# A change to a kernel

A Trainium2 kernel in raw Bass. Each change is traced through the code before it is run; then its result is given, and at the end why.

## The inputs

From the reference program:

~~~python
D_MODEL = 1024
BATCH = 1
SEQ = 256
DEPTH = 2
CHUNK = 64
Q_BLOCK = 128
ROPE_BASE = 10000.0
EPS = 1e-6
MLA_HEADS = 8
MLA_NOPE = 64
MLA_ROPE = 32
MLA_V = 64
MLA_Q_LORA = 256
MLA_KV_LORA = 128
FOX_HEADS = 8
FOX_DIM = 64
RET_HEADS = 4
RET_QK = 256
RET_V = 512
N_GROUPS = 4
EXPERTS_PER_GROUP = 8
N_EXPERTS = N_GROUPS * EXPERTS_PER_GROUP
TOP_K = 2
D_EXPERT = 512
MOE_BLOCK = 128
N_EVEN = (DEPTH + 1) // 2
N_ODD = DEPTH // 2
EVEN_IN = MLA_Q_LORA + MLA_KV_LORA + MLA_ROPE + 3 * FOX_HEADS * FOX_DIM + FOX_HEADS
EVEN_MIX = MLA_HEADS * MLA_V + FOX_HEADS * FOX_DIM
ODD_IN = 2 * RET_HEADS * RET_QK + 2 * RET_HEADS * RET_V
ODD_MIX = RET_HEADS * RET_V
kernel_name = 'hybrid_mla_fox_retention_hmoe'
_drawn_inputs = setup_inputs
def setup_inputs(seed: int = 0) -> dict:
    key = jax.random.key(seed)
    ks = jax.random.split(key, 24)
    nrm = lambda k, shape, fan_in: jax.random.normal(k, shape, jnp.float32) * (fan_in ** -0.5)
    gain = lambda k, shape: 1.0 + 0.02 * jax.random.normal(k, shape, jnp.float32)
    return {
        'x': jax.random.normal(ks[0], (BATCH, SEQ, D_MODEL), jnp.float32),
        'ln_mix_e': gain(ks[1], (N_EVEN, D_MODEL)),
        'w_in_e': nrm(ks[2], (N_EVEN, D_MODEL, EVEN_IN), D_MODEL),
        'ln_q_e': gain(ks[3], (N_EVEN, MLA_Q_LORA)),
        'w_uq_e': nrm(ks[4], (N_EVEN, MLA_Q_LORA, MLA_HEADS * (MLA_NOPE + MLA_ROPE)), MLA_Q_LORA),
        'ln_kv_e': gain(ks[5], (N_EVEN, MLA_KV_LORA)),
        'w_ukv_e': nrm(ks[6], (N_EVEN, MLA_KV_LORA, MLA_HEADS * (MLA_NOPE + MLA_V)), MLA_KV_LORA),
        'b_f_e': 3.0 + 0.5 * jax.random.normal(ks[7], (N_EVEN, FOX_HEADS), jnp.float32),
        'w_out_e': nrm(ks[8], (N_EVEN, EVEN_MIX, D_MODEL), EVEN_MIX),
        'ln_mix_o': gain(ks[9], (N_ODD, D_MODEL)),
        'w_in_o': nrm(ks[10], (N_ODD, D_MODEL, ODD_IN), D_MODEL),
        'w_out_o': nrm(ks[11], (N_ODD, ODD_MIX, D_MODEL), ODD_MIX),
        'ln_ffn': gain(ks[12], (DEPTH, D_MODEL)),
        'w_rg': nrm(ks[13], (DEPTH, D_MODEL, N_GROUPS), D_MODEL),
        'b_rg': 0.01 * jax.random.normal(ks[14], (DEPTH, N_GROUPS), jnp.float32),
        'w_re': nrm(ks[15], (DEPTH, D_MODEL, N_EXPERTS), D_MODEL),
        'b_re': 0.01 * jax.random.normal(ks[16], (DEPTH, N_EXPERTS), jnp.float32),
        'w_gate': nrm(ks[17], (DEPTH, N_EXPERTS, D_MODEL, D_EXPERT), D_MODEL),
        'w_up': nrm(ks[18], (DEPTH, N_EXPERTS, D_MODEL, D_EXPERT), D_MODEL),
        'w_down': nrm(ks[19], (DEPTH, N_EXPERTS, D_EXPERT, D_MODEL), D_EXPERT),
        'ln_f': gain(ks[20], (D_MODEL,)),
    }
def setup_inputs(seed=0):
    import zlib
    import numpy as np
    out = dict(_drawn_inputs(seed))
    spreads = {}
    factors = {'ln_q_e': 3.503, 'ln_f': 8.715, 'b_rg': 3.245, 'b_re': 3.544}
    for name, (base, spread) in spreads.items():
        noise = np.random.default_rng([zlib.crc32(name.encode()), seed]).standard_normal(out[name].shape)
        drawn = base * np.exp(spread * noise) if base else spread * noise
        out[name] = __import__('jax').numpy.asarray(drawn.astype(out[name].dtype))
    for name, factor in factors.items():
        out[name] = (out[name] * factor).astype(out[name].dtype)
    return out
~~~

## The kernel

This version passes the check below. Parts that the changes do not touch are left out, as marked.

~~~python
import concourse.bass as bass
from concourse import mybir
from contextlib import ExitStack
import numpy as np
F32 = mybir.dt.float32
F32R = mybir.dt.float32r
I32 = mybir.dt.int32
ACT = mybir.ActivationFunctionType
ALU = mybir.AluOpType
AX = mybir.AxisListType
P = 128
SEQ = 256
TC = SEQ // P
D = 1024
DC = D // P
EPS = 1e-6
Q_LORA, KV_LORA, ROPE, NOPE, VD = 256, 128, 32, 64, 64
HEADS = 8
QK = NOPE + ROPE
# ... lines 20 to 23 left out
RH, RQK, RV = 4, 256, 512
GROUPS, PER, EXPERTS, DE = 4, 8, 32, 512
NR = GROUPS + EXPERTS
# ... lines 27 to 32 left out
DEEP = 4
BIG = 1e30
# ... lines 35 to 37 left out
for _n, _w in (("ident", 128), ("tri", 128), ("mla", 384), ("fox", 384), ("cos", 32), ("sin", 32),
               ("iota", 32), ("arg4", 4), ("arg8", 8), ("more", ROUNDS - 1), ("pick", 8)):
    CONSTS[_n] = (_at, _at + _w)
# ... lines 41 to 46 stand in the diff
    def done(self, name):
        assert self.names[self.next] == name, (name, self.names[self.next])
        self.next += 1
        return 1
    def at(self, name):
        return self.names.index(name) + 1
# ... lines 53 to 86 left out
def build(nc, x_in, ln_mix_e, w_in_e, ln_q_e, w_uq_e, ln_kv_e, w_ukv_e, b_f_e, w_out_e,
          ln_mix_o, w_in_o, w_out_o, ln_ffn, w_rg, b_rg, w_re, b_re, w_gate, w_up, w_down,
          ln_f, consts, consts_odd, out):
    ctx = ExitStack()
    with ctx:
        def sb(name, shape, dt=F32):
            return ctx.enter_context(nc.sbuf_tensor(name, shape, dt))
        def sem(name):
            return ctx.enter_context(nc.semaphore(name))
        base = (nc.sbuf_base + 31) // 32 * 32
        ring = sb("ring", [P, RING, UNIT])
        x = sb("x", [P, TC, D])
# ... lines 99 to 108 stand in the diff
        class Cut:
            def __init__(self, base):
# ... lines 111 to 131 left out
        cut = Cut(small)
        wr = cut(2 * DC * NR, "p (l c n) -> p l c n", l=2, c=DC)
        br = cut(2 * NR, "p (l n) -> p l n", l=2)
        ones = cut(1)
# ... lines 136 to 141 stand in the diff
        std = cut(2)
# ... lines 143 to 148 stand in the diff
        logf = cut(16, "p (c h) -> p c h", c=TC)
        cum = cut(16, "p (c h) -> p c h", c=TC)
        mx = cut(2 * DEEP, "p (b c) -> p b c", b=DEEP)
        nmx = cut(2 * DEEP, "p (b c) -> p b c", b=DEEP)
        sm = cut(2 * DEEP, "p (b c) -> p b c", b=DEEP)
        rsm = cut(2 * DEEP, "p (b c) -> p b c", b=DEEP)
# ... lines 155 to 165 stand in the diff
        zc = spare(TC * ZC, "p (c n) -> p c n", c=TC)
        lnqkv = spare(Q_LORA + KV_LORA)
# ... lines 168 to 183 left out
        cut = Cut(arena)
# ... lines 185 to 196 left out
        cut = Cut(arena)
        asg = cut(TC * EXPERTS, "p (c g j) -> p c g j", c=TC, g=GROUPS)
        gates = cut(TC * EXPERTS, "p (c e) -> p c e", c=TC)
        place = cut(TC * EXPERTS, "p (c e) -> p c e", c=TC)
# ... lines 201 to 206 stand in the diff
        hidT = cut(P, "p (k s) -> p k s", k=4)
# ... lines 208 to 214 stand in the diff
        first_gain_in = sem("first_gain_loaded")
        gain_in = [sem(f"gain{b}_loaded") for b in range(2)]
# ... lines 217 to 228 left out
        pe_s = sem("pe_steps")
        act_s = sem("act_steps")
        dve_s = sem("dve_steps")
# ... lines 232 to 244 left out
        odd_drained = [sem(f"odd_bank{b}_drained") for b in range(4)]
# ... lines 246 to 264 stand in the diff
            att_pe += [f"T{a}"] + ([f"S{a + 3}"] if a < 13 else []) + ([f"O{a - 1}"] if a else [])
        att_pe += ["O15"]
        router_pe = lambda l: [f"lg{l}", f"rk{l}"]
        PE = Steps(N["mix0"]["pe"] + ["Z0", "Z1", "QF0", "QF1", "KF0", "KF1", "VF0", "VF1", "CU", "CT", "CQ", "CK",
                                      "QA0", "QB0", "QA1", "QB1", "KN0", "KN1", "KN2", "KN3", "VM0", "VM1",
                                      "QT0", "QT1", "QT2", "QT3"] + att_pe + ["OUT0:0", "OUT0:1"]
                   + N["ffn0"]["pe"] + router_pe(0) + N["mix1"]["pe"] + N["ffn1"]["pe"] + router_pe(1))
        att_act = []
        for a in range(16):
# ... lines 274 to 279 stand in the diff
                  + N["fin"]["act"])
        att_dve = []
        for a in range(16):
            att_dve += [f"s{a}", f"m{a}"] + ([f"r{a - 1}"] if a else []) + ([f"oh{a // 2 - 2}", f"o{a // 2 - 2}"] if a % 2 == 0 and a > 2 else [])
# ... lines 284 to 291 stand in the diff
        def tall(s):
            return ring[:, s, :].rearrange("p (c n) -> p c n", c=4)
        z_w = ring[:, 0, 0:DC * ZC].rearrange("p (c n) -> p c n", c=DC)
# ... lines 295 to 316 left out
        def wide_of(s, n):
            return s[:, :, None].broadcast_to([P, TC, n])
        def four(v):
            return v[:, :, None, :].broadcast_to([P, TC, GROUPS, PER])
        def group_of(v):
            return v[:, :, :, None].broadcast_to([P, TC, GROUPS, PER])
# ... lines 323 to 328 left out
        def _(sp):
# ... lines 330 to 383 left out
            def load_odd(i, j):
# ... lines 385 to 393 left out
                else:
                    first = 2 * RH * RQK + (RH * RV if kind == "g" else 0)
                    sp.dma_start(wide(s), wi[:, :, bass.ds(h * RV + first, RV)]).then_inc(odd_here[s], 16)
            for j in range(4):
                sp.wait_ge(moe_used[0], n0 * (GROUPS * BODY_UNITS) + (j + 1))
# ... lines 399 to 402 left out
            for j in range(RING):
                sp.wait_ge(odd_used, 2 + RING + j - 3)
                load_odd(1, j)
                if j == 0:
                    sp.wait_ge(moe_used[0], n0 * (GROUPS * BODY_UNITS) + RING)
# ... lines 408 to 414 left out
            for c in range(TC):
                sp.wait_ge(dve_s, V.at(f"fin:xn{c}"))
# ... lines 417 to 419 left out
        def _(pool):
# ... lines 421 to 425 left out
            pool.dma_start(gain[:, 1, :], bcast(ln_ffn[0:1, :], D)).then_inc(gain_in[1], 16)
            stage_g = ring[:, 0, DC * ZC:DC * (ZC + 2 * GROUPS)].rearrange("p (l n) -> p l n", l=2)
            stage_e = ring[:, 0, DC * (ZC + 2 * GROUPS):DC * (ZC + 2 * NR)].rearrange("p (l n) -> p l n", l=2)
            pool.dma_start(br[:, 0, 0:GROUPS], bcast(b_rg[0:1, :], GROUPS)).then_inc(small_in, 16)
            pool.dma_start(br[:, 1, 0:GROUPS], bcast(b_rg[1:2, :], GROUPS)).then_inc(small_in, 16)
# ... lines 431 to 436 stand in the diff
                pool.dma_start(stage_e[:, l, :], w_re[l].rearrange("(p c) n -> p (c n)", c=DC)).then_inc(router_in, 16)
            pool.wait_ge(router_in, 64)
            for l in range(2):
                nc.gpsimd.tensor_copy(wr[:, l, :, 0:GROUPS], stage_g[:, l, :].rearrange("p (c n) -> p c n", c=DC)
                                      ).then_inc(ready, 1)
                nc.gpsimd.tensor_copy(wr[:, l, :, GROUPS:], stage_e[:, l, :].rearrange("p (c n) -> p c n", c=DC)
                                      ).then_inc(ready, 1)
            pool.wait_ge(dve_s, V.at("mix0:xn1"))
            pool.dma_start(gain[:, 0, :], bcast(ln_mix_o[0:1, :], D)).then_inc(gain_in[0], 16)
# ... lines 446 to 453 left out
            def link(ins):
                links[0] += 1
                ins.then_inc(chain_p, 1)
# ... lines 457 to 472 stand in the diff
            gating(0)
            pool.wait_ge(dve_s, V.at("mix1:xn1"))
            pool.dma_start(gain[:, 0, :], bcast(ln_f[None, :], D)).then_inc(gain_in[0], 16)
            gating(1)
        @block.tensor
        def _(pe):
            ident = C("ident")
            def transposed_norm(e):
                for c in range(TC):
                    pe.wait_ge(dve_s, V.at(f"{e}:xn{c}"))
                    for half in range(2):
# ... lines 484 to 486 left out
                        last.then_inc(pe_s, PE.done(f"{e}:xT{2 * c + half}"))
# ... lines 488 to 508 left out
            def x_all(k):
# ... lines 510 to 516 stand in the diff
                return exh[:, k, :], exl[:, k, :]
            def even_half(u):
                def half(i):
                    pe.wait_ge(even_low, split_before(u) + i + 1)
                return half
# ... lines 522 to 654 left out
                nc.tensor.matmul(ob[r:r + 64, P:SEQ], v[:, 1, h * 64:(h + 1) * 64], probT[:, a % 2, 256:384],
                                 start=False, stop=True).then_inc(pe_s, PE.done(f"O{a}"))
# ... lines 657 to 666 stand in the diff
                return split_project(acc[2 * c + hf][:, :],
                                     lambda k: tuple(o_[:, 4 * u + first + k, tok(c)] for o_ in (oh, ol)),
                                     lambda k: (hi[:, first + k, cols], lo[:, first + k, cols]),
                                     n=n, first=False, last_one=(u == 1 and first + n == 4))
# ... lines 671 to 713 left out
            def experts(l):
                m = M[l]
                e_ = f"ffn{l}"
                transposed_norm(e_)
                pe.wait_ge(ready, 5)
                for c in range(TC):
# ... lines 720 to 726 stand in the diff
                nc.tensor.matmul(wk[1][:, 32:64], C("tri"), a_[1], start=True, stop=False)
                nc.tensor.matmul(wk[1][:, 32:64], all_ones, a_[0], start=False, stop=True)
# ... lines 729 to 734 left out
                with pe.Fori(0, nr) as r:
                    with pe.Fori(0, GROUPS) as i:
# ... lines 737 to 739 left out
                        def combine(quad):
                            pe.wait_ge(m["y_copied"], (it * PER + 4 * quad) * 2 + 9)
                            pe.wait_ge(m["g_copied"], it * 2 + (quad + 2))
                            for c in range(TC):
                                for hf in range(2):
                                    last = nc.tensor.matmul(acc[2 * c + hf][:, :], gT[:, tok(c)],
# ... lines 746 to 751 stand in the diff
                            quad = e // 4
                            if e % 4 == 0:
                                pe.wait_ge(m["g_copied"], it * 2 + (quad + 1))
                                for half in range(2):
                                    b = wk[2 - half]
# ... lines 757 to 798 left out
                            pe.sem_inc(moe_used[l], 1)
# ... lines 800 to 808 stand in the diff
                def fill(name, hp):
# ... lines 810 to 818 left out
                def qk(hp, passed):
                    hi, lo, quarter = parts("qk", hp)
                    for j, name in enumerate("qk"):
                        b, f = fill(name, hp)
                        for m_ in range(2):
                            cols = slice(j * RQK + m_ * P, j * RQK + (m_ + 1) * P)
# ... lines 825 to 864 left out
                def out_proj(hp):
                    hi, lo, quarter = parts("wo", hp)
                    for c in range(TC):
                        pe.wait_ge(O["yT_done"], i * 4 + (2 * hp + c + 1))
                        for hf in range(2):
                            cols = slice(hf * 512, (hf + 1) * 512)
# ... lines 871 to 890 left out
        def _(act):
            links = [0]
            def link(ins):
                links[0] += 1
                ins.then_inc(chain_a, 1)
                act.wait_ge(chain_a, links[0])
            warmed = [0]
            def preload(function):
# ... lines 899 to 920 stand in the diff
                    nc.scalar.activation(xnT[:, 0:4, c * P:(c + 1) * P],
                                         wk[2 * c][:, :].rearrange("p (k t) -> p k t", k=4),
                                         ACT.Copy).then_inc(act_s, A.done(f"{e}:xT{2 * c}"))
            def high(u_slot, h_slot, n, first, done, pieces=2, which=None):
                for i in range(pieces) if which is None else (which,):
                    if i == 0:
                        first()
                    cols = slice(i * n // pieces, (i + 1) * n // pieces)
                    nc.scalar.activation(part[h_slot][:, cols], ring[:, u_slot, cols], ACT.Copy).then_inc(done, 1)
# ... lines 930 to 932 left out
            def high_xT(e):
                for b in range(4):
                    act.wait_ge(pe_s, PE.at(f"{e}:xT{b}"))
                    c, half = b // 2, b % 2
                    nc.scalar.activation(xh[:, 4 * half:4 * half + 4, c * P:(c + 1) * P],
                                         wk[b][:, :].rearrange("p (k t) -> p k t", k=4),
                                         ACT.Copy).then_inc(act_s, A.done(f"{e}:xh{b}"))
            act.wait_ge(ready, 1)
            preload(ACT.Sqrt)
            norm_stats("mix0", lambda c: act.wait_ge(x_in_sem[c], 16))
            drain_xT("mix0")
# ... lines 944 to 946 left out
            act.wait_ge(act_s, A.at("mix0:xT2"))
            act.wait_ge(dve_s, V.at("mix0:xT3"))
# ... lines 949 to 952 left out
            for c in range(TC):
                act.wait_ge(pe_s, PE.at(f"Z{c}"))
                nc.scalar.activation(zc[:, c, :], wk[c][:, 0:ZC], ACT.Copy).then_inc(act_s, A.done(f"Z{c}"))
            act.wait_ge(act_s, A.at("Z1"))
            for c in range(TC):
                nc.scalar.activation(cqT[:, c, :], zc[:, c, 0:Q_LORA], ACT.Square, accum_out=s4[:, 2 * c:2 * c + 1])
                last = nc.scalar.activation(probT[:, c, 0:KV_LORA], zc[:, c, Q_LORA:Q_LORA + KV_LORA], ACT.Square,
                                            accum_out=s4[:, 2 * c + 1:2 * c + 2])
# ... lines 961 to 991 left out
            nc.scalar.activation(k96T[64:96, :, :], wk[2][64:96, None, SEQ:2 * SEQ].broadcast_to([32, HEADS, SEQ]),
                                 ACT.Copy).then_inc(act_s, A.done("kpe"))
            banks = {"QA0": 3, "QB0": 0, "QA1": 1, "QB1": 3}
            for c in range(TC):
                for i, name in enumerate(("QA", "QB")):
                    act.wait_ge(pe_s, PE.at(f"{name}{c}"))
                    nc.scalar.activation(q_tok[:, c, i * 384:(i + 1) * 384], wk[banks[f"{name}{c}"]][:, 0:384], ACT.Copy,
                                         scale=QK ** -0.5).then_inc(act_s, A.done(f"{name}{c}"))
            for m_, b in ((0, 2), (2, 1)):
                act.wait_ge(pe_s, PE.at(f"KN{m_}"))
                nc.scalar.activation(k96T[0:64, 2 * m_:2 * m_ + 2, :], wk[b][0:64, :].rearrange("p (c t) -> p c t", c=2),
                                     ACT.Copy).then_inc(act_s, A.done(f"KN{m_}"))
            act.wait_ge(pe_s, PE.at("VM0"))
            nc.scalar.activation(vm[:, 0, :], wk[2][:, :], ACT.Copy).then_inc(act_s, A.done("VM0"))
            for m_, b in ((0, 1), (2, 2)):
                act.wait_ge(pe_s, PE.at(f"QT{m_}"))
                nc.scalar.activation(q96T[0:QK, 2 * m_:2 * m_ + 2, :], wk[b][0:QK, :].rearrange("p (c t) -> p c t", c=2),
                                     ACT.Copy).then_inc(act_s, A.done(f"QT{m_}"))
# ... lines 1010 to 1015 left out
            for a in range(16):
                act.wait_ge(dve_s, V.at(f"m{a}"))
                for c, lo, n in SEG:
                    last = nc.scalar.activation(prob[:, a % DEEP, lo:lo + n], prob[:, a % DEEP, lo:lo + n], ACT.Exp,
                                                bias=nmx[:, a % DEEP, c:c + 1], accum_out=sm[:, a % DEEP, c:c + 1])
# ... lines 1021 to 1026 left out
            drain_probT(14)
            drain_probT(15)
# ... lines 1029 to 1045 stand in the diff
                with act.Fori(0, nr) as r:
                    with act.Fori(0, GROUPS) as i:
                        it = r * GROUPS + i
                        for e in range(PER):
                            n_ = it * PER + e
# ... lines 1051 to 1068 left out
                return lambda c: act.wait_ge(m["combined0" if c == 0 else "combined"], nr * (GROUPS * 2) + c)
# ... lines 1070 to 1075 left out
            with act.Fori(0, RH // 2) as i:
# ... lines 1077 to 1093 left out
                def stats(hp):
# ... lines 1095 to 1099 left out
                    nc.scalar.activation(std, ms, ACT.Sqrt).then_inc(O["std_done"], 1)
# ... lines 1101 to 1105 left out
                def odd_high_of(j):
                    kind = ODD_ORDER[j][0]
                    h_slot, s_ = odd_parts(j)
                    def first():
# ... lines 1110 to 1133 left out
        def _(dve):
            links = [0]
            def link(ins):
                links[0] += 1
# ... lines 1138 to 1158 stand in the diff
                        dve.wait_ge(gain_loaded, 16 * loads)
# ... lines 1160 to 1172 stand in the diff
                    nc.vector.tensor_copy(xnT[:, 4:8, c * P:(c + 1) * P],
                                          wk[2 * c + 1][:, :].rearrange("p (k t) -> p k t", k=4)
                                          ).then_inc(dve_s, V.done(f"{e}:xT{2 * c + 1}"))
            def drain(dst, name, src):
                dve.wait_ge(pe_s, PE.at(name))
                nc.vector.tensor_copy(dst, src).then_inc(dve_s, V.done(name))
            def low(u_slot, h_slot, n, highs, done, pieces=2, which=None):
                for i in range(pieces) if which is None else (which,):
                    cols = slice(i * n // pieces, (i + 1) * n // pieces)
# ... lines 1182 to 1188 left out
            def low_xT(e):
                for b in range(4):
                    dve.wait_ge(act_s, A.at(f"{e}:xh{b}"))
                    c, half = b // 2, b % 2
                    if half == 0:
                        dve.wait_ge(pe_s, PE.at(f"{e}:xT{2 * c + 1}"))
# ... lines 1195 to 1197 left out
            norm("mix0", lambda c: dve.wait_ge(x_in_sem[c], 16), 0, first_gain_in)
            drain_xT("mix0")
            for i in range(2):
                dve.wait_ge(act_s, A.at(f"exh{i}"))
                tt(exl[:, 4 * i:4 * i + 4, :], xnT[:, 4 * i:4 * i + 4, :], exh[:, 4 * i:4 * i + 4, :].bitcast(F32),
                   ALU.subtract).then_inc(dve_s, V.done(f"exl{i}"))
# ... lines 1204 to 1207 left out
            tt(zlog, zc[:, :, FQ:ZC], bf[:, None, :].broadcast_to([P, TC, HEADS]), ALU.add).then_inc(dve_s, V.done("zlog"))
# ... lines 1209 to 1212 left out
            two = lambda b: b[:, :].rearrange("p (c t) -> p c t", c=2)
# ... lines 1214 to 1260 left out
            drain(k96T[0:64, 6:8, :], "KN3", two(wk[3])[0:64])
            drain(vm[:, 1, :], "VM1", wk[0][:, :])
            drain(q96T[0:QK, 2:4, :], "QT1", two(wk[3])[0:QK])
            drain(q96T[0:QK, 6:8, :], "QT3", two(wk[0])[0:QK])
            def drain_o(pair):
# ... lines 1266 to 1269 left out
                tt(ol[:, pair, :], bank, oh[:, pair, :].bitcast(F32), ALU.subtract).then_inc(dve_s, V.done(f"o{pair}"))
            def invert(a):
                dve.wait_ge(act_s, A.at(f"e{a}"))
                nc.vector.reciprocal(rsm[:, a % DEEP, :], sm[:, a % DEEP, :]).then_inc(dve_s, V.done(f"r{a}"))
            for a in range(16):
# ... lines 1275 to 1290 left out
                ts(nmx[:, a % DEEP, :], mx[:, a % DEEP, :], -1.0, None, ALU.mult).then_inc(dve_s, V.done(f"m{a}"))
# ... lines 1292 to 1298 left out
            drain_o(6)
# ... lines 1300 to 1338 stand in the diff
                link(ts(rt[0:1, 28:28 + ROUNDS - 1], C("more", 1), mc[0:1, :], None, ALU.is_lt))
                link(nc.vector.reduce_sum(more, rt[0:1, 28:28 + ROUNDS - 1], AX.X))
                ts(rounds[0:1, l:l + 1], more, 1.0, None, ALU.add).then_inc(rounds_set[l], 1)
                link(tt(place, rank, asg.rearrange("p c g j -> p c (g j)"), ALU.mult))
# ... lines 1343 to 1346 left out
                with dve.Fori(0, nr) as r:
                    with dve.Fori(0, GROUPS) as i:
# ... lines 1349 to 1355 left out
                        dve.wait_ge(pool_s, G.at(f"gates{l}"))
# ... lines 1357 to 1393 left out
            with dve.Fori(0, RH // 2) as i:
# ... lines 1395 to 1398 left out
                def rotate(hp):
                    for j, (name, dst) in enumerate((("q", qT), ("k", kT))):
                        b, d = got(name, hp)
                        src = b[:, :].rearrange("p (m t) -> p m t", m=2)
# ... lines 1403 to 1474 left out
~~~

## The check

Each version is built for the chip and then run in the instruction-level simulator with its race detector on. The run must end, and the outputs must be finite and agree with the reference within bounds. A version can fail by a data race, a semaphore race, a deadlock, NaN or inf, wrong values, a read of memory that it has not written, or a refusal by the build. The simulator fills memory that was never written with NaN and refuses most reads of bytes that still belong to an earlier tile.

## Change 1, to the kernel above

~~~diff
--- before.py
+++ after.py
@@ -41,6 +41,7 @@
     _at += _w
 NCONST = _at
 NODD = 512 + RH * 384
+NARENA = 9984
 class Steps:
     def __init__(self, names):
         self.names, self.next = list(names), 0
@@ -99,10 +100,10 @@
         xn = sb("xn", [P, TC, DC, P])
         xnT = sb("xnT", [P, DC, SEQ])
         gain = sb("gain", [P, 2, D])
-        arena = sb("arena", [P, 9984])
+        arena = sb("arena", [P, NARENA])
         const = sb("const", [P, NCONST])
         pick = sb("pick", [P, HEADS], F32R)
-        small = sb("small", [P, 976])
+        small = sb("small", [P, 1008])
         rounds = sb("rounds", [1, 2], I32)
         def C(name, rows=P):
             return const[0:rows, CONSTS[name][0]:CONSTS[name][1]]
@@ -136,6 +137,7 @@
         all_ones = ones.broadcast_to([P, P])
         bf = cut(HEADS)
         ss = cut(2)
+        eps = cut(1)
         s2 = cut(2)
         ms = cut(2)
         warm = cut(12)
@@ -143,6 +145,13 @@
         rstd = cut(2)
         s4 = cut(4)
         r4 = cut(4)
+        pair_gap = cut(TC * GROUPS, "p (c g) -> p c g", c=TC)
+        pair_exp = cut(TC * GROUPS, "p (c g) -> p c g", c=TC)
+        best1 = cut(TC * GROUPS, "p (c g) -> p c g", c=TC)
+        best2 = cut(TC * GROUPS, "p (c g) -> p c g", c=TC)
+        spot = cut(TC * GROUPS, "p (c g) -> p c g", c=TC)
+        share1 = cut(TC * GROUPS, "p (c g) -> p c g", c=TC)
+        share2 = cut(TC * GROUPS, "p (c g) -> p c g", c=TC)
         zlog = cut(16, "p (c h) -> p c h", c=TC)
         zabs = cut(16, "p (c h) -> p c h", c=TC)
         zexp = cut(16, "p (c h) -> p c h", c=TC)
@@ -155,11 +164,8 @@
         lg = cut(2 * NR, "p (c n) -> p c n", c=TC)
         oh4 = cut(8, "p (c n) -> p c n", c=TC)
         t4 = cut(8, "p (c n) -> p c n", c=TC)
-        oh8 = cut(32, "p (k c n) -> p k c n", k=2, c=TC)
-        t8 = cut(16, "p (c n) -> p c n", c=TC)
-        el, el2, ge1, ge2 = zabs, zexp, zlog, cum
         rt = cut(36)
-        gmax, first, m1, m2, p2, sg4, sg8, pr1, pr2, den, p1, ga, gb = (rt[:, 2 * k:2 * k + 2] for k in range(13))
+        gmax, first, sg4, p1 = (rt[:, 2 * k:2 * k + 2] for k in range(4))
         mc, more = rt[:, 26:27], rt[0:1, 27:28]
         cut = Cut(arena)
         spare = Cut(ring[:, 4, 2 * HEADS * QK + 1024:])
@@ -201,6 +207,8 @@
         tmp = cut(TC * EXPERTS, "p (c g j) -> p c g j", c=TC, g=GROUPS)
         sel = cut(TC * PER * SLOTS, "p (c e s) -> p c e s", c=TC, e=PER)
         gsel = cut(TC * PER * SLOTS, "p (c e s) -> p c e s", c=TC, e=PER)
+        best = cut(2 * TC * EXPERTS, "p (k c g j) -> p k c g j", k=2, c=TC, g=GROUPS)
+        rest = cut(TC * EXPERTS, "p (c g j) -> p c g j", c=TC, g=GROUPS)
         xg = cut(2 * DC * 4 * SLOTS, "p (b c s) -> p b c s", b=2, c=DC)
         act_g = cut(P)
         hid = cut(P)
@@ -208,7 +216,8 @@
         ye = cut(D)
         gT = cut(SEQ)
         assert cut.used <= 7680
-        acc = [ctx.enter_context(nc.psum_tensor(f"acc{i}", [P, 512], F32)) for i in range(4)]
+        total = ctx.enter_context(nc.psum_tensor("total", [P, TC, D], F32))
+        acc = [total[:, i // 2, (i % 2) * 512:(i % 2 + 1) * 512] for i in range(4)]
         wk = [ctx.enter_context(nc.psum_tensor(f"wk{i}", [P, 512], F32)) for i in range(4)]
         x_in_sem = [sem(f"x_chunk{c}_loaded") for c in range(TC)]
         const_in = sem("consts_loaded")
@@ -246,19 +255,21 @@
         O = {n: sem(f"o_{n}") for n in ("qT_done", "kT_done", "v_done", "sT_done", "sg_done", "y_done", "yT_done",
                                         "sq_done", "std_done",
                                         "ms_done", "rs_done", "ra_done", "yh_done", "out0", "out1")}
-        SUMMED = ("ffn0", "mix1", "ffn1")
         def norm_steps(e):
             chunks = range(TC)
-            act = sum([([f"{e}:sb{c}"] if e != "mix0" else []) + [f"{e}:sa{c}", f"{e}:std{c}"] for c in chunks], [])
-            copy = lambda name: [f"{e}:{name}"] if e in SUMMED else []
-            dve = sum([copy(f"xa{c}") + [f"{e}:b{c}"] + copy(f"x{c}") + [f"{e}:xn{c}"] for c in chunks], [])
+            transposed = [f"{e}:xT{i}" for i in range(4)]
+            if e in ("ffn0", "ffn1"):
+                return {"pe": transposed, "dve": [f"{e}:xa0", f"{e}:xn0", f"{e}:xa1", f"{e}:xn1", f"{e}:xT3", f"{e}:rs", f"{e}:lg"],
+                        "act": [f"{e}:{s}" for s in ("sb0", "ms0", "sa0", "std0", "sb1", "ms1", "xT0", "xT1", "sa1", "xT2", "std1", "xs0", "xs1")]}
+            act = sum([[f"{e}:sa{c}", f"{e}:std{c}"] for c in chunks], [])
+            dve = [f"{e}:xn{c}" for c in chunks]
             if e == "fin":
                 return {"act": act, "dve": dve}
             if e == "mix1":
                 drains = [[f"{e}:x{k}{b}" for b in range(4)] for k in "hl"]
             else:
                 drains = [[f"{e}:xT{b}" for b in range(k, 4, 2)] for k in range(2)]
-            return {"act": act + drains[0], "dve": dve + drains[1], "pe": [f"{e}:xT{i}" for i in range(4)]}
+            return {"act": act + drains[0], "dve": dve + drains[1], "pe": transposed}
         N = {e: norm_steps(e) for e in ("mix0", "ffn0", "mix1", "ffn1", "fin")}
         att_pe = ["S0", "S1", "S2"]
         for a in range(16):
@@ -274,6 +285,7 @@
             att_act += [f"e{a}"] + ([f"p{a - 2}"] if a > 1 else [])
         att_act += ["p14", "p15"]
         router_act = lambda l: [f"ge{l}", f"ee{l}"]
+        router_dve = lambda l: [f"gd{l}", f"gap{l}", f"asg{l}", f"share{l}"]
         A = Steps(N["mix0"]["act"] + ["exh0", "exh1", "Z0", "Z1", "sq4", "QF0", "zabs", "zexp", "zln", "std4", "QF1", "VF0", "CT", "CQ", "kpe",
                                       "QA0", "QB0", "QA1", "QB1", "KN0", "KN2", "VM0", "QT0", "QT2"]
                   + att_act + N["ffn0"]["act"] + router_act(0) + N["mix1"]["act"] + N["ffn1"]["act"] + router_act(1)
@@ -284,8 +296,8 @@
         att_dve += ["r15", "oh6", "o6", "oh7", "o7"]
         V = Steps(N["mix0"]["dve"] + ["exl0", "exl1", "zlog", "ms4", "KF0", "KF1", "logf", "VF1", "cqn", "kpe", "CU", "CTl", "CK",
                                       "rope0", "rope1", "KN1", "KN3", "VM1", "QT1", "QT3"] + att_dve
-                  + N["ffn0"]["dve"] + ["gd0", "ed0", "asg0", "den0"] + N["mix1"]["dve"]
-                  + N["ffn1"]["dve"] + ["gd1", "ed1", "asg1", "den1"] + N["fin"]["dve"])
+                  + N["ffn0"]["dve"] + router_dve(0) + N["mix1"]["dve"]
+                  + N["ffn1"]["dve"] + router_dve(1) + N["fin"]["dve"])
         G = Steps([f"n{a}" for a in range(16)] + ["gates0", "gates1"])
         def wide(s):
             return ring[:, s, :].rearrange("p (c n) -> p c n", c=DC)
@@ -431,6 +443,7 @@
             pool.dma_start(br[:, 0, GROUPS:], bcast(b_re[0:1, :], EXPERTS)).then_inc(small_in, 16)
             pool.dma_start(br[:, 1, GROUPS:], bcast(b_re[1:2, :], EXPERTS)).then_inc(small_in, 16)
             nc.gpsimd.memset(warm, 1.0)
+            nc.gpsimd.memset(eps, EPS)
             nc.gpsimd.memset(ones, 1.0).then_inc(ready, 1)
             for l in range(2):
                 pool.dma_start(stage_g[:, l, :], w_rg[l].rearrange("(p c) n -> p (c n)", c=DC)).then_inc(router_in, 16)
@@ -457,16 +470,16 @@
                 pool.wait_ge(chain_p, links[0])
             def gating(l):
                 tt = nc.gpsimd.tensor_tensor
-                pool.wait_ge(dve_s, V.at(f"den{l}"))
-                tt(ga, p1, pr1, ALU.mult)
-                link(tt(gb, p1, pr2, ALU.mult))
-                tt(ga, ga, den, ALU.mult)
-                link(tt(gb, gb, den, ALU.mult))
-                tt(ge1, oh8[:, 0], wide_of(ga, PER), ALU.mult)
-                link(tt(ge2, oh8[:, 1], wide_of(gb, PER), ALU.mult))
-                link(tt(ge1, ge1, ge2, ALU.add))
-                tt(gates.rearrange("p c (g j) -> p c g j", g=GROUPS), four(ge1), group_of(oh4), ALU.mult
+                pool.wait_ge(dve_s, V.at(f"share{l}"))
+                gq = best1
+                link(tt(gq, oh4, wide_of(p1, GROUPS), ALU.mult))
+                tt(share1, share1, gq, ALU.mult)
+                link(tt(share2, share2, gq, ALU.mult))
+                tt(best[:, 0], best[:, 0], group_of(share1), ALU.mult)
+                link(tt(best[:, 1], best[:, 1], group_of(share2), ALU.mult))
+                tt(gates.rearrange("p c (g j) -> p c g j", g=GROUPS), best[:, 0], best[:, 1], ALU.add
                    ).then_inc(pool_s, G.done(f"gates{l}"))
+            pool.wait_ge(act_s, A.at("ffn0:sa1"))
             pool.wait_ge(dve_s, V.at("ffn0:xn1"))
             pool.dma_start(gain[:, 1, :], bcast(ln_ffn[1:2, :], D)).then_inc(gain_in[1], 16)
             pool.dma_start(odd, consts_odd).then_inc(odd_in, 16)
@@ -510,7 +523,10 @@
                 return xh[:, k, :].rearrange("p (c t) -> p c t", c=TC), xl[:, :, k, :]
             def normed(e, c):
                 pe.wait_ge(act_s, A.at(f"{e}:xT{2 * c}"))
-                pe.wait_ge(dve_s, V.at(f"{e}:xT{2 * c + 1}"))
+                if e != "mix0" and c == 0:
+                    pe.wait_ge(act_s, A.at(f"{e}:xT1"))
+                else:
+                    pe.wait_ge(dve_s, V.at(f"{e}:xT{2 * c + 1}"))
             def ex_tok(c):
                 return lambda k: (exh[:, k, tok(c)], exl[:, k, tok(c)])
             def ex_all(k):
@@ -657,10 +673,6 @@
             def seed(c, hf):
                 nc.tensor.matmul(acc[2 * c + hf][:, :], ident, x[:, c, hf * 512:(hf + 1) * 512],
                                  start=True, stop=False, skip_group_check=True)
-            def seed_wide():
-                for c in range(TC):
-                    for hf in range(2):
-                        seed(c, hf)
             def even_out(u, c, hf, first, n):
                 hi, lo = (shaped(part[s_], UNIT, 4) for s_ in even_parts(5 + u))
                 cols = slice(hf * 512, (hf + 1) * 512)
@@ -720,7 +732,6 @@
                     normed(e_, c)
                     last = project(wk[0][:, c * 64:c * 64 + NR], lambda k: xnT[:, k, tok(c)], lambda k: wr[:, l, k, :])
                 last.then_inc(pe_s, PE.done(f"lg{l}"))
-                seed_wide()
                 pe.wait_ge(dve_s, V.at(f"asg{l}"))
                 a_ = [asg[:, c, :, :].rearrange("p g j -> p (g j)") for c in range(TC)]
                 nc.tensor.matmul(wk[1][:, 0:32], C("tri"), a_[0], start=True, stop=True)
@@ -746,6 +757,7 @@
                                                             ye[:, hf * 512:(hf + 1) * 512],
                                                             start=False, stop=False, skip_group_check=True)
                                 last.then_inc(m["combined0" if c == 0 else "combined"], 1)
+                        pe.wait_ge(act_s, A.at(f"{e_}:xs1"))
                         pe.wait_ge(m["sel_ready"], it + 1)
                         for e in range(PER):
                             n_ = it * PER + e
@@ -800,9 +812,6 @@
                         combine(1)
             experts(0)
             transposed_norm("mix1")
-            pe.wait_ge(dve_s, V.at("mix1:x1"))
-            pe.wait_ge(act_s, A.at("mix1:sa1"))
-            seed_wide()
             pe.wait_ge(dve_s, V.at("mix1:xl3"))
             pe.sem_inc(odd_used, 2)
             with pe.Fori(0, RH // 2) as i:
@@ -899,22 +908,29 @@
                 k = warmed[0]
                 warmed[0] += 1
                 nc.scalar.activation(warm[:, 1 + k:2 + k], warm[:, 0:1], function)
+            def root_mean(e, c, junk):
+                src = x[:, c, :] if e == "mix0" else total[:, c, :]
+                nc.scalar.activation(junk, src, ACT.Square, accum_out=ss[:, c:c + 1]
+                                     ).then_inc(act_s, A.done(f"{e}:sa{c}"))
+            def root(e, c, rest=None):
+                act.wait_ge(act_s, A.at(f"{e}:sa{c}"))
+                nc.scalar.activation(std[:, c:c + 1], ss[:, c:c + 1], ACT.Sqrt, scale=1.0 / D,
+                                     bias=eps[:, 0:1] if rest is None else rest[:, c:c + 1]
+                                     ).then_inc(act_s, A.done(f"{e}:std{c}"))
             def norm_stats(e, arrived):
                 for c in range(TC):
                     arrived(c)
-                    def squares(half, sums):
-                        src = x[:, c, half * 512:(half + 1) * 512] if e == "mix0" else acc[2 * c + half][:, :]
-                        return nc.scalar.activation(xn[:, c, 4 * half:4 * half + 4, :].rearrange("p a b -> p (a b)"),
-                                                    src, ACT.Square, accum_out=sums[:, c:c + 1])
-                    if e != "mix0":
-                        squares(1, s2).then_inc(act_s, A.done(f"{e}:sb{c}"))
-                    if e in SUMMED:
-                        act.wait_ge(dve_s, V.at(f"{e}:xa{c}"))
-                    squares(0, ss).then_inc(act_s, A.done(f"{e}:sa{c}"))
-                    act.wait_ge(act_s, A.at(f"{e}:sa{c}"))
-                    act.wait_ge(dve_s, V.at(f"{e}:b{c}"))
-                    nc.scalar.activation(std[:, c:c + 1], ss[:, c:c + 1], ACT.Sqrt, scale=1.0 / D,
-                                         bias=ms[:, c:c + 1]).then_inc(act_s, A.done(f"{e}:std{c}"))
+                    junk = xn[:, c, :, :].rearrange("p a b -> p (a b)")
+                    if e == "mix1":
+                        junk = arena[:, 1024:2048]
+                    root_mean(e, c, junk)
+                    root(e, c)
+            def turn_out(e, b):
+                act.wait_ge(pe_s, PE.at(f"{e}:xT{b}"))
+                half = 4 * (b % 2)
+                nc.scalar.activation(xnT[:, half:half + 4, (b // 2) * P:(b // 2 + 1) * P],
+                                     wk[b][:, :].rearrange("p (k t) -> p k t", k=4),
+                                     ACT.Copy).then_inc(act_s, A.done(f"{e}:xT{b}"))
             def drain_xT(e):
                 for c in range(TC):
                     act.wait_ge(pe_s, PE.at(f"{e}:xT{2 * c}"))
@@ -1029,17 +1045,42 @@
             preload(ACT.Sqrt)
             def experts(l, arrived):
                 m = M[l]
-                norm_stats(f"ffn{l}", arrived)
+                e_ = f"ffn{l}"
+                junk = arena[:, NARENA - D:NARENA].rearrange("p (h n) -> p h n", h=2)
+                def upper_squares(c):
+                    arrived(c)
+                    if c:
+                        act.wait_ge(act_s, A.at(f"{e_}:sa0"))
+                    nc.scalar.activation(junk[:, 1, :], acc[2 * c + 1], ACT.Square, accum_out=s2[:, c:c + 1]
+                                         ).then_inc(act_s, A.done(f"{e_}:sb{c}"))
+                    act.wait_ge(act_s, A.at(f"{e_}:sb{c}"))
+                    nc.scalar.activation(ms[:, c:c + 1], s2[:, c:c + 1], ACT.Identity, scale=1.0 / D, bias=eps[:, 0:1]
+                                         ).then_inc(act_s, A.done(f"{e_}:ms{c}"))
+                def lower_squares(c):
+                    act.wait_ge(dve_s, V.at(f"{e_}:xa{c}"))
+                    nc.scalar.activation(junk[:, 0, :], acc[2 * c], ACT.Square, accum_out=ss[:, c:c + 1]
+                                         ).then_inc(act_s, A.done(f"{e_}:sa{c}"))
+                upper_squares(0)
+                lower_squares(0)
+                root(e_, 0, ms)
+                upper_squares(1)
+                turn_out(e_, 0)
+                turn_out(e_, 1)
+                lower_squares(1)
+                turn_out(e_, 2)
+                root(e_, 1, ms)
                 preload(ACT.Exp)
-                drain_xT(f"ffn{l}")
+                act.wait_ge(dve_s, V.at(f"{e_}:rs"))
+                for c in range(TC):
+                    act.wait_ge(pe_s, PE.at(f"{e_}:xT{2 * c + 1}"))
+                    nc.scalar.activation(xn[:, c, :, :], xn[:, c, :, :], ACT.Copy, scale=rstd[:, c:c + 1]
+                                         ).then_inc(act_s, A.done(f"{e_}:xs{c}"))
                 act.wait_ge(dve_s, V.at(f"gd{l}"))
                 for c in range(TC):
                     last = nc.scalar.activation(t4[:, c, :], t4[:, c, :], ACT.Exp, accum_out=sg4[:, c:c + 1])
                 last.then_inc(act_s, A.done(f"ge{l}"))
-                act.wait_ge(dve_s, V.at(f"ed{l}"))
-                for c in range(TC):
-                    nc.scalar.activation(t8[:, c, :], t8[:, c, :], ACT.Exp, accum_out=sg8[:, c:c + 1])
-                nc.scalar.activation(p2, p2, ACT.Exp).then_inc(act_s, A.done(f"ee{l}"))
+                act.wait_ge(dve_s, V.at(f"gap{l}"))
+                nc.scalar.activation(pair_exp, pair_gap, ACT.Exp).then_inc(act_s, A.done(f"ee{l}"))
                 preload(ACT.Silu)
                 act.wait_ge(rounds_set[l], 1)
                 nr = act.value_load(rounds[0:1, l:l + 1], min_val=1, max_val=ROUNDS)
@@ -1138,21 +1179,11 @@
                 ins.then_inc(chain_v, 1)
                 dve.wait_ge(chain_v, links[0])
             tt, ts, stt = nc.vector.tensor_tensor, nc.vector.tensor_scalar, nc.vector.scalar_tensor_tensor
+            def by_eight(v):
+                return v.rearrange("p (a b) -> p b a", b=DC)
             def norm(e, arrived, slot, gain_loaded, loads=1):
                 for c in range(TC):
                     arrived(c)
-                    if e in SUMMED:
-                        nc.vector.tensor_copy(x[:, c, 0:512], acc[2 * c][:, :]).then_inc(dve_s, V.done(f"{e}:xa{c}"))
-                    if e == "mix0":
-                        link(stt(xn[:, c, 4:8, :].rearrange("p a b -> p (a b)"), x[:, c, 512:], 1.0, x[:, c, 512:],
-                                 ALU.mult, ALU.mult, accum_out=s2[:, c:c + 1]))
-                    else:
-                        dve.wait_ge(act_s, A.at(f"{e}:sb{c}"))
-                    ts(ms[:, c:c + 1], s2[:, c:c + 1], 1.0 / D, EPS, ALU.mult, ALU.add
-                       ).then_inc(dve_s, V.done(f"{e}:b{c}"))
-                    if e in SUMMED:
-                        nc.vector.tensor_copy(x[:, c, 512:], acc[2 * c + 1][:, :]).then_inc(dve_s, V.done(f"{e}:x{c}"))
-                        dve.wait_ge(dve_s, V.at(f"{e}:x{c}"))
                     dve.wait_ge(act_s, A.at(f"{e}:std{c}"))
                     link(nc.vector.reciprocal(rstd[:, c:c + 1], std[:, c:c + 1]))
                     if c == 0:
@@ -1160,13 +1191,13 @@
                     if e == "fin":
                         for hf in range(2):
                             cols = slice(hf * 512, (hf + 1) * 512)
-                            last = stt(x[:, c, cols], acc[2 * c + hf][:, :], rstd[:, c:c + 1], gain[:, slot, cols],
+                            last = stt(x[:, c, cols], total[:, c, cols], rstd[:, c:c + 1], gain[:, slot, cols],
                                        ALU.mult, ALU.mult)
                         last.then_inc(dve_s, V.done(f"{e}:xn{c}"))
                     else:
-                        stt(xn[:, c, :, :], x[:, c, :].rearrange("p (a b) -> p b a", b=DC), rstd[:, c:c + 1],
-                            gain[:, slot, :].rearrange("p (a b) -> p b a", b=DC), ALU.mult, ALU.mult
-                            ).then_inc(dve_s, V.done(f"{e}:xn{c}"))
+                        src = x[:, c, :] if e == "mix0" else total[:, c, :]
+                        stt(xn[:, c, :, :], by_eight(src), rstd[:, c:c + 1], by_eight(gain[:, slot, :]),
+                            ALU.mult, ALU.mult).then_inc(dve_s, V.done(f"{e}:xn{c}"))
             def drain_xT(e):
                 for c in range(TC):
                     dve.wait_ge(pe_s, PE.at(f"{e}:xT{2 * c + 1}"))
@@ -1300,39 +1331,60 @@
             drain_o(7)
             def experts(l, arrived):
                 m = M[l]
-                norm(f"ffn{l}", arrived, 1, gain_in[1], l + 1)
-                drain_xT(f"ffn{l}")
+                e_ = f"ffn{l}"
+                for c in range(TC):
+                    arrived(c)
+                    if c == 0:
+                        dve.wait_ge(gain_in[1], 16 * (l + 1))
+                    for hf, name in enumerate(("xa", "xn")):
+                        if hf:
+                            dve.wait_ge(act_s, A.at(f"{e_}:sb{c}"))
+                        tt(xn[:, c, :, 64 * hf:64 * hf + 64], by_eight(acc[2 * c + hf]),
+                           by_eight(gain[:, 1, hf * 512:(hf + 1) * 512]), ALU.mult
+                           ).then_inc(dve_s, V.done(f"{e_}:{name}{c}"))
+                dve.wait_ge(pe_s, PE.at(f"{e_}:xT3"))
+                nc.vector.tensor_copy(xnT[:, 4:8, P:2 * P], wk[3][:, :].rearrange("p (k t) -> p k t", k=4)
+                                      ).then_inc(dve_s, V.done(f"{e_}:xT3"))
+                dve.wait_ge(act_s, A.at(f"{e_}:std1"))
+                nc.vector.reciprocal(rstd, std).then_inc(dve_s, V.done(f"{e_}:rs"))
+                dve.wait_ge(dve_s, V.at(f"{e_}:rs"))
                 dve.wait_ge(pe_s, PE.at(f"lg{l}"))
-                logits = wk[0][:, 0:128].rearrange("p (c n) -> p c n", c=TC)[:, :, 0:NR]
-                link(tt(lg, logits, br[:, l:l + 1, :].broadcast_to([P, TC, NR]), ALU.add))
+                for c in range(TC):
+                    last = stt(lg[:, c, :], wk[0][:, c * 64:c * 64 + NR], rstd[:, c:c + 1], br[:, l, :],
+                               ALU.mult, ALU.add)
+                last.then_inc(dve_s, V.done(f"{e_}:lg"))
+                dve.wait_ge(dve_s, V.at(f"{e_}:lg"))
+                ea = lg[:, :, GROUPS:].rearrange("p c (g j) -> p c g j", g=GROUPS)
                 gl = lg[:, :, 0:GROUPS]
-                def first_max(dst, vals, best, arg, n, t):
-                    link(tt(t, vals, wide_of(best, n), ALU.is_equal))
-                    ar = C(arg)[:, None, :].broadcast_to([P, TC, n])
-                    link(tt(t, t, ar, ALU.mult))
-                    link(nc.vector.tensor_reduce(first, t, AX.X, ALU.min))
-                    link(tt(dst, ar, wide_of(first, n), ALU.is_equal))
-                link(nc.vector.reduce_max(gmax, gl, AX.X))
-                first_max(oh4, gl, gmax, "arg4", GROUPS, t4)
+                ar4 = C("arg4")[:, None, :].broadcast_to([P, TC, GROUPS])
+                ar8 = C("arg8")[:, None, None, :].broadcast_to([P, TC, GROUPS, PER])
+                one, two = best[:, 0], best[:, 1]
+                nc.vector.reduce_max(gmax, gl, AX.X)
+                link(nc.vector.reduce_max(best1, ea, AX.X))
+                tt(oh4, gl, wide_of(gmax, GROUPS), ALU.is_equal)
+                link(tt(one, ea, group_of(best1), ALU.is_equal))
+                tt(oh4, oh4, ar4, ALU.mult)
+                link(tt(one, one, ar8, ALU.mult))
+                nc.vector.tensor_reduce(first, oh4, AX.X, ALU.min)
+                link(nc.vector.tensor_reduce(spot, one, AX.X, ALU.min))
+                tt(oh4, ar4, wide_of(first, GROUPS), ALU.is_equal)
+                link(tt(one, ar8, group_of(spot), ALU.is_equal))
                 tt(t4, gl, wide_of(gmax, GROUPS), ALU.subtract).then_inc(dve_s, V.done(f"gd{l}"))
-                ea = lg[:, :, GROUPS:].rearrange("p c (g j) -> p c g j", g=GROUPS)
-                link(tt(tmp, ea, oh4[:, :, :, None].broadcast_to([P, TC, GROUPS, PER]), ALU.mult))
-                link(nc.vector.reduce_sum(el, tmp.rearrange("p c g j -> p c j g"), AX.X))
-                link(nc.vector.reduce_max(m1, el, AX.X))
-                first_max(oh8[:, 0], el, m1, "arg8", PER, t8)
-                link(stt(el2, oh8[:, 0], -BIG, el, ALU.mult, ALU.add))
-                link(nc.vector.reduce_max(m2, el2, AX.X))
-                first_max(oh8[:, 1], el2, m2, "arg8", PER, t8)
-                tt(t8, el, wide_of(m1, PER), ALU.subtract)
-                tt(p2, m2, m1, ALU.subtract).then_inc(dve_s, V.done(f"ed{l}"))
-                link(tt(el2, oh8[:, 0], oh8[:, 1], ALU.add))
-                tt(asg, four(el2), group_of(oh4), ALU.mult).then_inc(dve_s, V.done(f"asg{l}"))
+                link(stt(rest, one, -BIG, ea, ALU.mult, ALU.add))
+                link(nc.vector.reduce_max(best2, rest, AX.X))
+                tt(pair_gap, best2, best1, ALU.subtract).then_inc(dve_s, V.done(f"gap{l}"))
+                link(tt(two, rest, group_of(best2), ALU.is_equal))
+                link(tt(two, two, ar8, ALU.mult))
+                link(nc.vector.tensor_reduce(spot, two, AX.X, ALU.min))
+                link(tt(two, ar8, group_of(spot), ALU.is_equal))
+                link(tt(tmp, one, two, ALU.add))
+                tt(asg, tmp, group_of(oh4), ALU.mult).then_inc(dve_s, V.done(f"asg{l}"))
                 dve.wait_ge(act_s, A.at(f"ee{l}"))
-                nc.vector.reciprocal(p1, sg4)
-                link(nc.vector.reciprocal(pr1, sg8))
-                link(tt(pr2, p2, pr1, ALU.mult))
-                link(tt(den, pr1, pr2, ALU.add))
-                nc.vector.reciprocal(den, den).then_inc(dve_s, V.done(f"den{l}"))
+                link(ts(spot, pair_exp, 1.0, None, ALU.add))
+                link(nc.vector.reciprocal(share1, spot))
+                tt(share2, pair_exp, share1, ALU.mult)
+                dve.wait_ge(act_s, A.at(f"ge{l}"))
+                nc.vector.reciprocal(p1, sg4).then_inc(dve_s, V.done(f"share{l}"))
                 dve.wait_ge(pe_s, PE.at(f"rk{l}"))
                 rank = wk[1][:, 0:64].rearrange("p (c e) -> p c e", c=TC)
                 link(nc.vector.reduce_max(mc, wk[1][:, 64:96], AX.X))
~~~

### Trace

1. Hunks in order.
- `NARENA = 9984` names the arena width; `small` grows from 976 to 1008 words.
- New cuts in `small`: `eps` and seven [2,4] router tiles. `oh8`, `t8` and the aliases `el, el2, ge1, ge2` go, and `rt` keeps four pairs.
- The arena's expert layout gains `best` (128) and `rest` (64). PSUM `acc` becomes four slices of `total`.
- `norm_steps`, `router_dve` and the Steps lists change.
- Pool: memset of `eps`, new `gating`, a new wait on `ffn0:sa1`.
- PE: `normed` takes chunk 0 from ACT, `seed_wide` and its waits go, and a wait on `xs1` arrives.
- ACT: whole-row squares, new expert norm, in-place scaling of `xn`.
- DVE: `xn` is total times gain, `rstd` enters at the logits, and the top-2 runs over all groups at once.

2. Space and banks. `total` is 2 x 1024 x 4 B = 8 KiB, four banks; with `wk[0..3]` that makes eight, as before. `acc[i]` is `total[:, i // 2, (i % 2) * 512:...]`, so each is one whole bank and a matmul still targets one. In `small`, 57 words come and 48 go, a net of 9 against 32 added. Arena: asg, gates, place and tmp take 256; `sel` and `gsel` are 512 each if SLOTS is 32, as `hidT`'s 4 x s = 128 suggests. `best` is then at 1280, `rest` at 1408, `xg` at 1472 to 3520, and `gT` ends at 5184, under `cut.used <= 7680`.

3. Can the residual live in PSUM without a reseed? `seed` uses `start=True` with x, and even_out follows with `first=False`. Formerly `x` was copied from acc and put back by `seed_wide`; the value was the same. The combine matmuls carry `start=False`. The Trainium skill's PSUM page says such a write adds where the written bit is set, and that VectorE and ScalarE never change the bits. The old seed stood before the whole expert loop and before the whole odd loop, so nothing inside those loops could restart these banks. The new sum is therefore continuous, and `fin` reads `total`. `x` keeps the input until `fin` writes it as staging.

4. ACT order in ffn: sb0, ms0, sa0, std0, sb1, ms1, xT0, xT1, sa1, xT2, std1, xs0, xs1. The code runs upper(0), lower(0), root 0, upper(1), turn_out 0 and 1, lower(1), turn_out 2, root 1, then the two scalings: identical. DVE runs xa0, xn0, xa1, xn1, xT3, rs, lg, then gd, gap, asg, share: identical. mix0, mix1 and fin give sa0, std0, sa1, std1 and xn0, xn1, as listed.

5. Does that crossing of waits deadlock? ACT sb0 needs only arrival; DVE xa0 likewise. xn0 waits for sb0, sa0 for xa0. sb1 waits for sa0; xa1 follows xn0; xn1 waits for sb1. turn_out 0 needs PE xT0, which needs xn0. sa1 needs xa1. turn_out 2 needs PE xT2, which needs xn1, already released by sb1. std1, rs, xs0 and xs1 follow. PE's logits need xT0 to xT3, none of them behind lg. No cycle.

6. Could two engines meet in one bank? For c=0, ACT reads acc[1] while DVE reads acc[0]; DVE turns to acc[1] only after sb0, ACT to acc[0] only after xa0. ACT on acc[3] beside DVE on acc[1] or acc[2] is disjoint. In mix1 and fin, DVE touches `total[:, c]` only after std{c}, while ACT is at chunk c+1, another bank pair. PE's first combine comes behind `A.at(f"{e_}:xs1")`, which needs rs and so every DVE and ACT read of acc.

7. The mix1 removal took PE's waits on x1 and sa1. What replaces them? `pe.wait_ge(dve_s, V.at("mix1:xl3"))` lies after xn1 in DVE's list; xn1 waited for std1, hence sa1. The odd output cannot reach acc before the reads end.

8. `eps`: memset on Pool before the `ones` memset that raises `ready`. ACT has `act.wait_ge(ready, 1)` before its first norm. Each Q7 core finishes its share of one instruction before the next, so the later completion covers `eps`. `ms` goes from ACT to ACT: root waits for sa{c}, counted after ms{c}.

9. Values of `xn`. With d = 8a + b, half hf holds a in 64hf to 64hf+63; `xn[:, c, :, 64 * hf:64 * hf + 64]` and `by_eight(acc[...])` are both [128, 8, 64]. Logits are linear, so `stt(lg, wk[0], rstd, br)` restores the scale before the bias. ACT then scales `xn` in place, after rs and PE's transposes of that chunk (`xT{2c+1}`); PE gathers only after xs1.

10. Router. Group maximum and expert maxima use the same masked `arg` minimum as the old `first_max`, per group. Unlinked first instructions precede a linked second on the same in-order queue, and the link waits for the later one. `share1` = 1/(1+e), `share2` = e times it: the renormalised top-2 pair. `p1` = 1/sg4 waits for ge. Pool multiplies by `oh4*p1`, and the gates are the sum. `spot` is overwritten only after the linked compare that read it. Pool writes `best1` and `best` only behind `share{l}`, after DVE's last read. `rest` is a three-free-dim stt whose patterns fold to two; all in SBUF.

11. mix1's junk, `arena[:, 1024:2048]`, covers the tail of gsel, best, rest and the start of xg. ACT starts after the last chunk-0 combine; PE's remaining chunk-1 combine reads `gT` and `ye`, at 3904 and up. gsel and xg were consumed earlier in PE's order. Closed for the printed layout; the odd layout is left out.

12. The ffn junk is arena 8960 to 9984. Does the odd-constants DMA land there? Its place is left out, but `pool.wait_ge(act_s, A.at("ffn0:sa1"))` stands before that DMA, and sa1 is the last junk write. In ffn1 the junk comes after odd output arrives.

13. The same junk in ffn0: sb0 may start once chunk 0 is out, while PE still reads `oh` and `ol` at tok(1) for OUT0:1. If those were at the arena's tail, that would be a race. Their cuts are left out, so nothing printed shows it; it stays as risk. Chunk-1 writes come after arrival 1.

14. Gain slot 1 is refilled after xn1, its last DVE reader; `16 * (l + 1)` matches its two loads. `rstd` is rewritten in mix1 after mix1:std0, behind xs1 in ACT order.

15. Weighing: no printed line shows a fault. The riskiest new access is the ACT junk in the arena's tail, closed against the odd DMA by the `ffn0:sa1` wait and open only against unseen attention buffers. The forecast is that the version passes, with a data race as the main alternative.

Verdict before the run: it passes the check (chance of passing: 77 in 100).

### Result

The version passed the check. It also gave the right result on a Trainium2 chip.

## Why change 1 passed

A near version failed with a data race:

~~~text
PsumBankConflict: PSUM bank conflict (core 0): DVE READ(total) and the earlier Activation READ(total) both use PSUM bank 0, partitions 0-31, and nothing orders them: the earlier instruction is Activation instruction #102 and engine DVE is only synchronized with Activation instructions through #100.
Prior Instruction I-4515 : ACT Activation wait:S[pe_steps]>=79 out=[dt.float32@arena_set+8960:[[9984, 128], [1, 1024]], dt.float32@small_set+657:[[1008, 128], [1, 1]]] in=[dt.float32@total_set:[[2048, 128], [1, 1024]], 0, 1, 0] func=ActivationFunctionType.Square  update:S[act_steps]++1
[cut]
~~~

From that version to this one (the hunks that bear on the fault; 2 others are left out):

~~~diff
--- before.py
+++ after.py
@@ -259,6 +260,6 @@
             transposed = [f"{e}:xT{i}" for i in range(4)]
             if e in ("ffn0", "ffn1"):
-                return {"pe": transposed, "dve": [f"{e}:xn0", f"{e}:xn1", f"{e}:xT3", f"{e}:rs", f"{e}:lg"],
-                        "act": [f"{e}:{s}" for s in ("sa0", "std0", "xT0", "xT1", "sa1", "xT2", "std1", "xs0", "xs1")]}
+                return {"pe": transposed, "dve": [f"{e}:xa0", f"{e}:xn0", f"{e}:xa1", f"{e}:xn1", f"{e}:xT3", f"{e}:rs", f"{e}:lg"],
+                        "act": [f"{e}:{s}" for s in ("sb0", "ms0", "sa0", "std0", "sb1", "ms1", "xT0", "xT1", "sa1", "xT2", "std1", "xs0", "xs1")]}
             act = sum([[f"{e}:sa{c}", f"{e}:std{c}"] for c in chunks], [])
             dve = [f"{e}:xn{c}" for c in chunks]
@@ -1045,15 +1047,27 @@
                 m = M[l]
                 e_ = f"ffn{l}"
-                junk = arena[:, NARENA - D:NARENA]
-                arrived(0)
-                root_mean(e_, 0, junk)
-                root(e_, 0)
+                junk = arena[:, NARENA - D:NARENA].rearrange("p (h n) -> p h n", h=2)
+                def upper_squares(c):
+                    arrived(c)
+                    if c:
+                        act.wait_ge(act_s, A.at(f"{e_}:sa0"))
+                    nc.scalar.activation(junk[:, 1, :], acc[2 * c + 1], ACT.Square, accum_out=s2[:, c:c + 1]
+                                         ).then_inc(act_s, A.done(f"{e_}:sb{c}"))
+                    act.wait_ge(act_s, A.at(f"{e_}:sb{c}"))
+                    nc.scalar.activation(ms[:, c:c + 1], s2[:, c:c + 1], ACT.Identity, scale=1.0 / D, bias=eps[:, 0:1]
+                                         ).then_inc(act_s, A.done(f"{e_}:ms{c}"))
+                def lower_squares(c):
+                    act.wait_ge(dve_s, V.at(f"{e_}:xa{c}"))
+                    nc.scalar.activation(junk[:, 0, :], acc[2 * c], ACT.Square, accum_out=ss[:, c:c + 1]
+                                         ).then_inc(act_s, A.done(f"{e_}:sa{c}"))
+                upper_squares(0)
+                lower_squares(0)
+                root(e_, 0, ms)
+                upper_squares(1)
                 turn_out(e_, 0)
                 turn_out(e_, 1)
-                arrived(1)
-                act.wait_ge(act_s, A.at(f"{e_}:sa0"))
-                root_mean(e_, 1, junk)
+                lower_squares(1)
                 turn_out(e_, 2)
-                root(e_, 1)
+                root(e_, 1, ms)
                 preload(ACT.Exp)
                 act.wait_ge(dve_s, V.at(f"{e_}:rs"))
@@ -1323,6 +1337,10 @@
                     if c == 0:
                         dve.wait_ge(gain_in[1], 16 * (l + 1))
-                    tt(xn[:, c, :, :], by_eight(total[:, c, :]), by_eight(gain[:, 1, :]), ALU.mult
-                       ).then_inc(dve_s, V.done(f"{e_}:xn{c}"))
+                    for hf, name in enumerate(("xa", "xn")):
+                        if hf:
+                            dve.wait_ge(act_s, A.at(f"{e_}:sb{c}"))
+                        tt(xn[:, c, :, 64 * hf:64 * hf + 64], by_eight(acc[2 * c + hf]),
+                           by_eight(gain[:, 1, hf * 512:(hf + 1) * 512]), ALU.mult
+                           ).then_inc(dve_s, V.done(f"{e_}:{name}{c}"))
                 dve.wait_ge(pe_s, PE.at(f"{e_}:xT3"))
                 nc.vector.tensor_copy(xnT[:, 4:8, P:2 * P], wk[3][:, :].rearrange("p (k t) -> p k t", k=4)
~~~

The change makes DVE multiply the residual straight from PSUM (`total`) by the gain in the expert norm while ACT squares it there; the kernel before it already had both engines read these banks, DVE by copies into `x`, under `xa` and `sb` waits. It could most easily have broken there. The skill's PSUM page decides it: two engines may not touch one bank and quadrant at once, reads against reads included.

In the near version ACT squared all of `total[:, 0, :]` in one instruction. DVE's `tt(xn[:, c, :, :], by_eight(total[:, c, :]), ...)` waited only for arrival and the gain. The message shows exactly that ACT read: `Square` over 1024 words of `total_set` into `arena_set+8960`, with DVE not ordered behind it, in bank 0. The DVE instruction is not printed; it is likely that `tt` for chunk 0.

This version splits by bank. ACT starts on `acc[2 * c + 1]` while DVE starts on `acc[2 * c]`. They swap through two waits: `act.wait_ge(dve_s, V.at(f"{e_}:xa{c}"))` before ACT's lower half, and `dve.wait_ge(act_s, A.at(f"{e_}:sb{c}"))` before DVE's upper half. Across chunks the banks differ. PE's first combine waits for `xs1`, and so for every such read. In `mix1` and `fin`, DVE reads chunk c only after `std{c}`, which follows the whole-row square.

The trace in hindsight. The forecast was right. Step 6 decided it: it asked about two engines in one bank and closed the question with the `sb0` and `xa0` swap, the very waits that the near version lacked. Step 5 showed that the crossing waits form no cycle. One detail in it is false: `xa0` does not need only arrival, since `dve.wait_ge(gain_in[1], 16 * (l + 1))` stands before it too; the second load of that gain waits only for `ffn0` steps, so the conclusion holds. Step 15 named ACT's junk write in the arena's tail as the riskiest access, while the near run failed at the PSUM reads that step 6 had closed. Steps 11 to 13 each met an arena layout that is left out, and step 12 closed its case by a wait; the clean race-detector run settles the doubt about `oh` and `ol`, and the chip gave the right result.

To carry over. When a change makes two engines read a residual directly from PSUM, check each pair of reads by bank and quadrant, and find the wait that keeps both engines from being in one bank together.
